# A change to a kernel

A Trainium2 kernel in raw Bass. Each change is traced through the code before it is run; then its result is given, and at the end why.

## The inputs

From the reference program:

~~~python
D_MODEL = 1024
BATCH = 1
SEQ = 256
DEPTH = 2
CTX_LEN = 256
GRID_W = 64
N_EVEN = (DEPTH + 1) // 2
N_ODD = DEPTH // 2
EPS = 1e-6
MLA_HEADS = 8
QK_NOPE = 64
QK_ROPE = 32
QK_HEAD = QK_NOPE + QK_ROPE
V_HEAD = 64
Q_LORA = 384
KV_LORA = 256
ROPE_BASE = 10000.0
Q_BLOCK = 128
FNET_GROUPS = 4
FNET_GROUP_W = 128
FNET_W = FNET_GROUPS * FNET_GROUP_W
CONF_GROUPS = 4
CONF_W = 512
CONF_WIDTH = 31
SC_W = 512
SC_WIDTH = 3
D_FF = -(-8 * D_MODEL // (3 * 256)) * 256
EVEN_KV_END = Q_LORA + KV_LORA + QK_ROPE
EVEN_IN = EVEN_KV_END + FNET_W
EVEN_MIX = MLA_HEADS * V_HEAD + FNET_W
ODD_IN = 2 * CONF_W + 3 * SC_W
ODD_MIX = CONF_W + SC_W
DEPTH_2 = 1
N_MIXERS = 2
N_MOD = 6
NORM_EPS = 1e-6
NA_HEADS = 16
NA_HEAD_DIM = D_MODEL // NA_HEADS
NA_WIN_H = 8
NA_WIN_W = 16
HY_FILTER_WIDTH = 64
HY_EMB_DIM = 33
HY_BANDS = (HY_EMB_DIM - 1) // 2
HY_SHORT_WIDTH = 3
HY_DECAY_TARGET = 1e-2
HY_SHORT_DECAY_PCT = 0.3
HY_LONG_DECAY_PCT = 1.5
D_FF_2 = 2816
FFN_CONV_WIDTH = 3
def setup_inputs(seed=0):
    out = dict(first_inputs(seed))
    for name, value in second_inputs(seed + 1).items():
        if name != "x":
            out[name + "_2"] = value
    return out
def setup_inputs(seed=0):
    import zlib
    import numpy as np
    out = dict(_drawn_inputs(seed))
    spreads = {}
    factors = {'ctx': 4.611,
     'a_q_ln_g': 8.0,
     'a_kv_ln_g': 8.0,
     'a_w_uq': 2.678,
     'a_w_uk': 2.957,
     'a_q_norm_g': 8.0,
     'a_k_norm_g': 8.0,
     'b_conf_dw_b': 8.0,
     'b_conf_ln_g': 7.388,
     'b_conf_ln_b': 8.0,
     'l0_norm1_2': 8.0,
     'l0_na_q_gain_2': 8.0,
     'l0_na_k_gain_2': 8.0,
     'l0_na_rpb_2': 8.0,
     'l0_ffn_conv_b_2': 31.669,
     'l0_norm2_2': 8.0}
    for name, (base, spread) in spreads.items():
        noise = np.random.default_rng([zlib.crc32(name.encode()), seed]).standard_normal(out[name].shape)
        drawn = base * np.exp(spread * noise) if base else spread * noise
        out[name] = jnp.asarray(drawn.astype(out[name].dtype))
    for name, factor in factors.items():
        out[name] = (out[name] * factor).astype(out[name].dtype)
    return out
~~~

## The kernel

This version passes the check below. Parts that the changes do not touch are left out, as marked.

~~~python
import math
from contextlib import ExitStack
import numpy as np
import concourse.bass as bass
from concourse import mybir
P = 128
D = 1024
KT = D // P
T = 256
F_FF = 2816
FT = F_FF // P
EPS = 1e-6
LAYERS = 3
MODS = 6 * KT
# ... lines 15 to 17 left out
NA_H, NA_D, GRID_W, WIN = 16, 64, 64, 16
ROWS = T // GRID_W
TOEP = 2 * GRID_W - 1
DRS = 2 * ROWS - 1
MASKED = -1e30
BLK = KT * P
# ... lines 24 to 26 left out
PROBS = 3
POOL_CONV = (0, 2)
TAP_RING = 8
BIASES = 4
# ... lines 31 to 46 left out
def splits_to(w):
    return w + 1 - sum(n <= w for n in WHOLE)
# ... lines 49 to 68 left out
    for w0, sums, first, cap in ((W_FF0, FF0_SUMS, 44, 96), (W_FF1, FF1_SUMS, 104, 132)):
# ... lines 70 to 108 left out
def constant_table():
# ... lines 110 to 121 left out
    inv = np.float32(10000.0) ** (-np.arange(per_axis, dtype=np.float32) / np.float32(per_axis))
# ... lines 123 to 134 left out
    norm = 1.0 / math.sqrt(T * P)
    both = np.stack([np.cos(w) * norm, -np.sin(w) * norm])
# ... lines 137 to 142 left out
def program(nc, weights, ada, xt_in, ctx1_in, ctx2_in, params_in, consts_in, rpb_in, out_t):
    fp, fr = mybir.dt.float32, mybir.dt.float32r
    ALU, ACT, AX = mybir.AluOpType, mybir.ActivationFunctionType, mybir.AxisListType
    MUL, ADD, SUB = ALU.mult, ALU.add, ALU.subtract
    ctx = ExitStack()
    with ctx:
        def sb(name, shape, dt=fp):
            return ctx.enter_context(nc.sbuf_tensor(name, shape, dt))
        def sem(name):
            return ctx.enter_context(nc.semaphore(name))
        w_raw = sb("w_raw", [P, RING, BLK])
        w_hi = sb("w_hi", [P, RING, BLK], fr)
# ... lines 155 to 162 stand in the diff
        mods = sb("mods", [P, LAYERS, MODS, 2])
        gain = sb("gain", [P, KT])
        eps = sb("eps", [P, 1])
        stat = sb("stat", [P, N_STAT])
        eps_q = sb("eps_q", [P, 1])
        eps_h = sb("eps_h", [P, 1])
        warmed = sb("warmed", [P, 1])
        ada_s = sb("ada_s", [P, 4 * P])
        o_unit = ada_s[:].rearrange("p (b t) -> p b t", b=2)
        big = sb("big", [P, 24 * 256])
# ... lines 173 to 178 left out
        work = sb("work", [P, (PROBS + 4) * 512])
# ... lines 180 to 184 left out
        act_f = work[:, 0:512].rearrange("p (b t) -> p b t", b=2)
        gate_f = work[:, 512:1024].rearrange("p (b t) -> p b t", b=2)
# ... lines 187 to 189 left out
        bank = [ctx.enter_context(nc.psum_tensor(f"bank{i}", [P, 2 * T], fp)) for i in range(8)]
# ... lines 191 to 193 left out
        def cc(name, lo=0, hi=None):
# ... lines 195 to 219 left out
        bias = sb("bias", [P, BIASES, GRID_W, DRS])
        cond_row = [bias[:].rearrange("p b c d -> p (b c d)")[:, 0:D], cc("dft_n")]
        in_ada = a_raw[:].rearrange("p s b -> p (s b)")[:, 0:IN_ADA * GRID_W * DRS]\
            .rearrange("p (h c d) -> p h c d", h=IN_ADA, c=GRID_W)
        def bias_of(h):
            s = h % BIAS_HOMES
            return bias[:, s] if s < BIASES else in_ada[:, s - BIASES]
        nsq = work[:, 0:1024].rearrange("p (b t) -> p b t", b=2)
# ... lines 228 to 233 stand in the diff
        a_loaded = [sem(f"a_loaded{i}") for i in range(AGRP)]
        fourth_loaded = [sem(f"fourth_group_loaded{i}") for i in range(AGRP)]
        hi_done, split_done, w_used = sem("w_hi_done"), sem("w_split_done"), sem("w_used")
        a_used = sem("ada_block_used")
        full = [sem(f"bank{i}_full") for i in range(8)]
        cs_ready, mod_ready, gain_ready = sem("cond_ready"), sem("mods_ready"), sem("gain_ready")
        const_ready, pads_ready = sem("const_ready"), sem("pads_ready")
# ... lines 241 to 248 left out
        tmp_ready, hhi_ready, hlo_ready = sem("norm_scaled"), sem("h_hi_ready"), sem("h_lo_ready")
        x_updated = sem("x_updated")
# ... lines 251 to 265 left out
        bias_ready, bias_used = sem("bias_masked"), sem("bias_used")
        ff_act, ff_mul, ff_hi, ff_lo = sem("ff_activated"), sem("ff_product"), sem("ff_hi"), sem("ff_lo")
        ff_pad, ff_cv = sem("ff_padded"), sem("ff_convolved")
        pT_other = sem("probT_ready_by_vector")
# ... lines 270 to 275 stand in the diff
                made_count[b] += 1
                made = (full[b], made_count[b])
            tiles[name] = (b, made, last_taken[b])
            last_taken[b] = taken
        def used(w):
            return (w_used, w + 1)
# ... lines 282 to 287 stand in the diff
            n = row_place(g)
            place_tile(("rows", g), 2 if n in (1, 3) else 6, (ada_copied, n + 1), (a_used, AGRP * (n + 1)))
            place_tile(("columns", g), (3, 4)[n % 2] if n < 4 else 6, (mod_ready, n + 1), (ada_turned, n + 1))
        def place_cond(n, banks):
            for half in range(2):
                place_tile(("cond", n, half), banks[half], (cond_copied, 2 * n + half + 1))
# ... lines 294 to 301 left out
        place_tile(("inv", "ql"), 6, (ltmp_ready, QL_T))
        place_stat("kv", 7)
        place_tile(("inv", "kv"), 4, (ltmp_ready, QL_T + KVL_T))
# ... lines 305 to 315 left out
            place_tile(("inv", "mk", h), 4 + h % 2, (head_ready, h + 1))
# ... lines 317 to 339 left out
                place_tile(("inv", 5), 6, (tmp_ready, KT * 6))
# ... lines 341 to 344 left out
                place_tile(("up", layer, s), 4 + s, (ff_mul, FT * (layer + 1) + s + 1), used(-1))
# ... lines 346 to 358 left out
            place_tile(("inv", "conf", half), 5, (cn_ready, half + 1))
# ... lines 360 to 383 left out
            place_tile(("gate", s), 6 + s, (ff_pad, FT), used(-1))
# ... lines 385 to 389 left out
        def wait_tile(eng, name):
            b, made, _ = tiles[name]
            eng.wait_ge(*made)
            return bank[b]
        def row_of(n):
            return 4 * (n // 4) + 2 * (n % 2) + n // 2 % 2
        def full_of(name):
            return full[tiles[name][0]]
        def wait_mods(eng, groups):
            eng.wait_ge(mod_ready, rows_before(groups))
# ... lines 400 to 406 stand in the diff
            if n == 5:
                return ctx_sq, k + 1
            return sq_ready, KT * (n - (n > 5)) + k + 1
# ... lines 410 to 414 left out
        def _(sp):
            def load_w(w, s):
                if w - RING in WHOLE:
                    sp.wait_ge(w_used, w - RING + 1)
                elif w >= RING:
                    sp.wait_ge(split_done, splits_to(w - RING))
# ... lines 421 to 440 left out
            sp.dma_start(xT[:], xt_in).then_inc(s_x, 16)
# ... lines 442 to 453 left out
            for pair in range(KT // 2):
                tiles_of = slice(2 * pair, 2 * pair + 2)
                sp.wait_ge(x_updated, 5 * KT + 2 * pair + 2)
                sp.dma_start(out_t[:, tiles_of, :], xT[:, tiles_of, :]).then_inc(stored, 16)
            sp.wait_ge(stored, 16 * KT // 2)
        @block.gpsimd
        def _(pool):
# ... lines 461 to 469 left out
            def add_squares(n):
                v = sq_of(n)
                for k in range(1, POOLED[n]):
                    pool.wait_ge(*squared(n, k))
                    nc.gpsimd.tensor_tensor(v[:, 0, :], v[:, 0, :], v[:, k, :], ADD).then_inc(added, 1)
# ... lines 475 to 477 left out
            def mask_bias(h):
                pool.wait_ge(b_loaded[h % BIAS_HOMES], 16 * (h // BIAS_HOMES + 1))
                nc.gpsimd.tensor_tensor(bias_of(h), bias_of(h), cc("mask").unsqueeze(2).broadcast_to([P, GRID_W, DRS]),
                                        ADD).then_inc(bias_ready, 1)
# ... lines 482 to 491 left out
            for m, (g, k) in enumerate(POOL_TAPS):
# ... lines 493 to 498 left out
                nc.gpsimd.tensor_tensor(cacc[:, g, :], first, tap[:, m % TAP_RING, :], ADD).then_inc(pool_taps, 1)
                if k == POOL_K - 1:
                    pool.wait_ge(pool_taps, added_to(m))
                    pool.wait_ge(base_ready, POOL_CONV.index(g) + 1)
                    nc.gpsimd.tensor_tensor(cacc[:, g, :], cacc[:, g, :], ccen[:, g, :], ADD).then_inc(pool_taps, 1)
# ... lines 504 to 522 left out
        def _(act):
            hi_next = [0]
            steps = [0]
            def split_hi(w, s, turn):
                act.wait_ge(w_loaded[s], 16 * turn)
                if not isinstance(w, int) or w >= RING:
                    act.wait_ge(w_used, w - (RING - 1))
                nc.scalar.copy(w_hi[:, s, :], w_raw[:, s, :]).then_inc(hi_done, 1)
# ... lines 531 to 546 left out
            def ada_copy(g):
# ... lines 548 to 550 left out
                nc.scalar.copy(ada_s[:], b[:, :]).then_inc(ada_copied, 1)
            def cond_copy(n, halves=range(2)):
                for half in halves:
                    b = wait_tile(act, ("cond", n, half))
                    nc.scalar.copy(cond_row[n][:, half * 512:(half + 1) * 512], b[:, :]).then_inc(cond_copied, 1)
            def square(n, k):
# ... lines 557 to 561 left out
                if src == "x" and upd:
                    act.wait_ge(x_updated, KT * (upd - 1) + k + 1)
# ... lines 564 to 566 left out
            def norm_root(n):
                act.wait_ge(const_ready, 3)
                root(("norm", n), D)
            def shift(n, k):
                _, c0, col, layer, which = NORMS[n]
                act.wait_ge(tmp_ready, KT * n + k + 1)
                sh = mods[:, layer, 3 * KT * which + k, col:col + 1]
                nc.scalar.activation(h_hi[:, k, c0:c0 + T], tmp[:, k, :], ACT.Identity, bias=sh).then_inc(hhi_ready, 1)
# ... lines 575 to 594 stand in the diff
                if n >= PROBS:
                    act.wait_ge(full_of((name, "tr", n - PROBS)), tiles[name, "tr", n - PROBS][1][1])
                nc.scalar.activation(prob[:, n % PROBS, :], b[:, :], ACT.Exp, bias=nmax[:, n:n + 1],
                                     scale=query_scale(n), accum_out=rsum[:, n:n + 1]).then_inc(exp_ready, 1)
            def attention(name, heads, at0, o0, query_scale, w_next, begun=0):
# ... lines 600 to 608 left out
                def out_copied(p):
# ... lines 610 to 612 left out
                    nc.scalar.copy(o_unit[:, p % 2, :], b[:, 0:T]).then_inc(o_copied, 1)
                def out_hi(p):
                    act.wait_ge(o_normed, at0 // 4 + p + 1)
                    nc.scalar.copy(h_hi[:, p, 0:T], o_unit[:, p % 2, :]).then_inc(o_hi, 1)
# ... lines 617 to 633 left out
            def ffn(layer):
                w0, g0 = (W_FF0, W_FF1, W_FF2)[layer], FT * layer
                split_to(w0 + LEAD - 1)
                def turn(i, splits_on=True, more=True):
                    def hi(j, on=True):
                        if on:
                            split_hi(3 * 2 * i + (w0 + j), (w0 + j) % RING, i + ((w0 + j) // RING + 1))
                    def activate(s):
                        b = tiles[("up", layer, s)][0]
                        if layer < 2:
                            act.wait_ge(w_used, 6 * i + (w0 + 2 * s + 2))
                            nc.scalar.activation(act_f[:, s, :], bank[b][:, 0:T], ACT.Silu).then_inc(ff_act, 1)
                        else:
# ... lines 647 to 652 stand in the diff
                        nc.scalar.activation(act_f[:, s, :], cv[:, s, 2, :], ACT.Gelu, bias=taps[:, s, 3:4])\
                            .then_inc(ff_act, 1)
                    def high(s):
                        act.wait_ge(ff_mul, 2 * i + (g0 + s + 3))
                        nc.scalar.copy(g_hi[:, s, :], gate_f[:, s, :]).then_inc(ff_hi, 1)
                    hi(4)
                    hi(5)
                    if layer < 2 and i == 0:
# ... lines 661 to 679 stand in the diff
                    turn(FT // 2 - 1, splits_on=False)
                hi_next[0] = w0 + 3 * FT + (LEAD if layer else 2)
            act.wait_ge(s_par, 16)
            nc.scalar.activation(cs[:].rearrange("p l k c -> p (l k c)"), pc("c", 0, LAYERS * KT * 2), ACT.Silu)\
# ... lines 684 to 703 left out
            def query_hi(k):
                act.wait_ge(ltmp_ready, k + 1)
                nc.scalar.copy(q_hi[k], tmp[:, 4 + k, :]).then_inc(lhi_ready, 1)
            for j in range(N_IN0):
# ... lines 708 to 730 left out
                else:
                    dst, n = ((cq[:, j, :], T) if j < 3 else (fu[:, j - 3, :], T) if j < 7 else (ckv[:, j - 7, :], 2 * T))
                    nc.scalar.copy(dst, b[:, 0:n]).then_inc(lat_ready, 1)
# ... lines 734 to 737 left out
            for g in range(FN_T):
                b = wait_tile(act, ("dft1", g))
                nc.scalar.copy(f1[:, g, :, :].rearrange("p u c -> p (u c)"), b[:, :]).then_inc(f1_ready, 1)
# ... lines 741 to 744 left out
            def fourier_hi(g):
                b = wait_tile(act, ("dft2", g))
                nc.scalar.copy(h_hi[:, 4 + g, 0:T], b[:, 0:T]).then_inc(o_hi, 1)
# ... lines 748 to 754 left out
            for t in range(4):
                b = wait_tile(act, ("v0", t))
                nc.scalar.copy(vals0[:, t, :], b[:, :]).then_inc(v_ready, 1)
# ... lines 758 to 841 left out
            def row_root(i):
                c0, c1 = STATS["qk", i]
                act.wait_ge(rows_summed, i + 1)
                nc.scalar.activation(stat[:, c0:c1], stat[:, c0:c1], ACT.Sqrt, bias=(eps if i < 8 else eps_h)[:],
                                     scale=1.0 / NA_D if i < 8 else 1.0).then_inc(root_ready, 1)
            def head_copy(i):
# ... lines 848 to 850 left out
                nc.scalar.activation(dst, b[:, :].rearrange("p (f t) -> p f t", f=4), ACT.Copy,
                                     scale=pc("na_k" if i < 8 else "na_q")).then_inc(head_ready, 1)
            def value_copy(half, t):
                b = wait_tile(act, ("v2", half, t))
                nc.scalar.copy(vals[:, t, half * 512:(half + 1) * 512], b[:, :]).then_inc(v_ready, 1)
# ... lines 856 to 876 left out
        def _(dve):
# ... lines 878 to 883 left out
            def split_lo(w, s, splits):
                dve.wait_ge(hi_done, splits)
                nc.vector.tensor_tensor(w_lo[:, s, :], w_raw[:, s, :], w_hi[:, s, :].bitcast(fp), SUB)\
                    .then_inc(split_done, 1)
# ... lines 888 to 893 left out
            def ada_take(g):
# ... lines 895 to 899 left out
                nc.vector.tensor_tensor(dst, bank_of[:, 0:2 * AGRP].rearrange("p (m c) -> p m c", c=2),
                                        b.unsqueeze(2).broadcast_to([P, AGRP, 2]), ADD).then_inc(mod_ready, 1)
            sums_next, bias_next = [0], [0]
            flat_mods = mods[:].rearrange("p l m c -> p (l m) c")
            def add_mod_biases(n):
                while bias_next[0] < n:
# ... lines 906 to 908 left out
                    nc.vector.tensor_tensor(of_group, of_group, pc("ada_b", AGRP * g, AGRP), ADD).then_inc(sum_mods, 1)
# ... lines 910 to 923 left out
            def invert(name):
                c0, c1 = STATS[name]
                dve.wait_ge(root_ready, STAT_ORDER.index(name) + 1)
                nc.vector.reciprocal(stat[:, c0:c1], stat[:, c0:c1]).then_inc(inv_ready, 1)
            def norm_gain(n):
                src, c0, col, layer, which = NORMS[n]
                m0 = 3 * KT * which
                if n == 1:
                    invert(("norm", 1))
# ... lines 933 to 939 stand in the diff
                else:
                    wait_mods(dve, MOD_GROUPS[n])
# ... lines 942 to 950 stand in the diff
                src, c0, col, layer, which = NORMS[n]
                m0 = 3 * KT * which
                dve.wait_ge(hhi_ready, KT * n + k + 1)
                nc.vector.scalar_tensor_tensor(
                    out=h_lo[:, k, c0:c0 + T], in0=tmp[:, k, :], scalar=mods[:, layer, m0 + k, col:col + 1],
                    in1=h_hi[:, k, c0:c0 + T].bitcast(fp), op0=ADD, op1=SUB).then_inc(hlo_ready, 1)
            def norm(n):
                norm_gain(n)
                norm_tiles(n, 0, KT)
# ... lines 960 to 970 left out
            def maximum(name, n):
                b = wait_tile(dve, (name, "sc", n))
                if name == "na":
# ... lines 974 to 976 left out
                    m0 = 3 + 2 * t
# ... lines 978 to 982 left out
                    if t == 1:
                        dve.sem_inc(bias_used, 1)
# ... lines 985 to 991 left out
            def attention(name, heads, at0, o0, w_next):
# ... lines 993 to 1002 left out
                def out_normed(p):
                    b = wait_tile(dve, (name, "o", p))
                    dve.wait_ge(o_copied, at0 // 4 + p + 1)
                    nc.vector.tensor_tensor(o_unit[:, p % 2, :], o_unit[:, p % 2, :], b[:, T:2 * T], MUL).then_inc(o_normed, 1)
# ... lines 1007 to 1029 left out
                if name == "na":
                    turned(2 * heads - 1)
                out_lo(heads // 2 - 2)
                out_normed(heads // 2 - 1)
# ... lines 1034 to 1043 stand in the diff
                                                   op0=MUL, op1=ADD).then_inc(x_updated, 1)
            def ffn(layer):
                w0, g0 = (W_FF0, W_FF1, W_FF2)[layer], FT * layer
                split_to(w0 + LEAD - 1)
                def turn(i, splits_on=True, more=True):
                    def lo(j, on=True):
                        if on:
                            split_lo(3 * 2 * i + (w0 + j), (w0 + j) % RING, 3 * 2 * i + splits_to(w0 + j))
                    def convolve(s):
                        at = PARAMS["ff_conv"][0]
                        nc.vector.tensor_copy(taps[:, s, :], par[:, bass.ds(8 * i + (at + 4 * s), 4)])\
                            .then_inc(dve_seq, 1)
                        dve.wait_ge(dve_seq, 2 * i + (seq[0] + s + 1))
                        dve.wait_ge(ff_pad, 2 * i + (s + 1))
                        nc.vector.tensor_scalar(cv[:, s, 0, :], gpad[:, s, 0:T], taps[:, s, 0:1], None, MUL)\
                            .then_inc(ff_cv, 1)
                        for m in (1, 2):
                            dve.wait_ge(ff_cv, 6 * i + (3 * s + m))
                            nc.vector.scalar_tensor_tensor(out=cv[:, s, m, :], in0=gpad[:, s, m:m + T],
                                                           scalar=taps[:, s, m:m + 1], in1=cv[:, s, m - 1, :],
                                                           op0=MUL, op1=ADD).then_inc(ff_cv, 1)
                    def product(s):
                        b = tiles[("up", layer, s)][0]
                        half = T if layer < 2 else 0
                        if layer == 2:
                            dve.wait_ge(w_used, 6 * i + (w0 + 2 * s + 2))
                        dve.wait_ge(ff_act, 2 * i + (g0 + s + 1))
                        nc.vector.tensor_tensor(gate_f[:, s, :], act_f[:, s, :], bank[b][:, half:half + T], MUL)\
                            .then_inc(ff_mul, 1)
                    def low(s):
# ... lines 1074 to 1079 stand in the diff
                    if layer == 1 and i == 3:
                        norm_gain(5)
                    lo(4)
                    lo(5)
                    if sums > 1:
                        sum_mod_blocks(1)
                    if layer == 1 and i >= 3:
                        scale(5, i - 3)
# ... lines 1088 to 1103 left out
                    if layer == 1 and i >= 3:
                        shift_low(5, i - 3)
                    lo(8, splits_on and more)
                    lo(9, splits_on and more)
                    if sums > 2 or sums == 1:
                        sum_mod_blocks(1)
                if layer < 2:
                    for i in range(FT // 2):
# ... lines 1112 to 1118 stand in the diff
                    seq[0] += FT
                lo_next[0] = w0 + 3 * FT + (LEAD if layer else 2)
                wait_mods(dve, 12 * (layer + 1))
                for j in range(KT):
                    b, made, _ = tiles["acc", layer, j // 2]
# ... lines 1124 to 1127 left out
                    nc.vector.scalar_tensor_tensor(out=xT[:, j, :], in0=bank[b][:, (j % 2) * T:(j % 2 + 1) * T],
                                                   scalar=mods[:, layer, 5 * KT + j, 0:1], in1=xT[:, j, :],
                                                   op0=MUL, op1=ADD).then_inc(x_updated, 1)
            nc.vector.memset(bank[6][:, :], 0.0).then_inc(ada_cleared, 1)
            nc.vector.memset(bank[2][:, :], 0.0).then_inc(ada_cleared, 1)
            dve.sem_inc(ff_mul, 2)
# ... lines 1134 to 1157 left out
            def query_lo(k):
                dve.wait_ge(lhi_ready, k + 1)
                nc.vector.tensor_tensor(q_lo[k], tmp[:, 4 + k, :], q_hi[k].bitcast(fp), SUB).then_inc(llo_ready, 1)
            for j in range(N_IN0):
# ... lines 1162 to 1171 left out
                if j == 7:
                    dve.wait_ge(hlo_ready, 2 * KT)
                    inv = wait_tile(dve, ("inv", "ql"))
                    for k in range(QL_T):
                        nc.vector.scalar_tensor_tensor(out=tmp[:, 4 + k, :], in0=cq[:, k, :], scalar=pc("q_ln", k),
                                                       in1=inv[:, 0:T], op0=MUL, op1=MUL).then_inc(ltmp_ready, 1)
# ... lines 1178 to 1194 left out
            inv = wait_tile(dve, ("inv", "kv"))
            for k in range(KVL_T):
                nc.vector.scalar_tensor_tensor(
                    out=tmp[:, 2 * k:2 * k + 2, :].rearrange("p a t -> p (a t)"), in0=ckv[:, k, :],
                    scalar=pc("kv_ln", k), in1=inv[:, :], op0=MUL, op1=MUL).then_inc(ltmp_ready, 1)
            for k in range(KVL_T):
                dve.wait_ge(lhi_ready, QL_T + k + 1)
                nc.vector.tensor_tensor(h_lo[:, 2 * k:2 * k + 2, T:2 * T], tmp[:, 2 * k:2 * k + 2, :],
                                        h_hi[:, 2 * k:2 * k + 2, T:2 * T].bitcast(fp), SUB).then_inc(llo_ready, 1)
# ... lines 1204 to 1235 left out
            for h in range(MLA_H):
                inv = wait_tile(dve, ("inv", "mk", h))
# ... lines 1238 to 1317 left out
            def conf_normed(half):
                g = 2 * half
                inv = wait_tile(dve, ("inv", "conf", half))
# ... lines 1321 to 1328 left out
            for j in range(N_IN1):
# ... lines 1330 to 1345 left out
                elif j >= 16:
                    g = j - 16
                    b = wait_tile(dve, ("in1", j))
                    nc.vector.tensor_tensor(sacc[:, g, :], b[:, 0:T], sacc[:, g, :], MUL).then_inc(sc_out, 1)
# ... lines 1350 to 1384 left out
            def row_sums(i):
                c0, c1 = STATS["qk", i]
                dve.wait_ge(row_sq, i + 1)
                nc.vector.tensor_reduce(stat[:, c0:c1], nsq[:, i % 2, :].rearrange("p (h d) -> p h d", d=NA_D), AX.X,
                                        ADD).then_inc(rows_summed, 1)
            def row_scale(i):
# ... lines 1391 to 1397 left out
                nc.vector.tensor_tensor(rows_of[:, i % 4, :].rearrange("p (h d) -> p h d", d=NA_D),
                                        b[:, :].rearrange("p (h d) -> p h d", d=NA_D),
                                        stat[:, c0:c1].unsqueeze(2).broadcast_to([P, 8, NA_D]), MUL).then_inc(row_scaled, 1)
            for s in range(N_QKV):
# ... lines 1402 to 1405 left out
                if s in SQUARED:
                    for i in SQUARED[s]:
                        row_sums(i)
                    for i in SQUARED[s]:
# ... lines 1410 to 1417 stand in the diff
            def split3(out, a_hi, a_lo, b_hi, b_lo, start, stop):
                nc.tensor.matmul(out, a_hi, b_hi, start=start, stop=False)
                nc.tensor.matmul(out, a_hi, b_lo, start=False, stop=False)
                return nc.tensor.matmul(out, a_lo, b_hi, start=False, stop=stop)
            def wtile(w, c0, n):
                return w_hi[:, w % RING, c0:c0 + n], w_lo[:, w % RING, c0:c0 + n]
            def split_ready(w):
                pe.wait_ge(split_done, splits_to(w))
# ... lines 1426 to 1471 left out
            def norm_sums(n, part=slice(None)):
                order = sum_order(n)
                b = bank[tiles["sum", ("norm", n)][0]]
                for k in order[part]:
                    if k == order[0]:
                        write_tile(pe, ("sum", ("norm", n)))
                    if k:
                        pe.wait_ge(*squared(n, k))
                    else:
                        pe.wait_ge(added, sum(POOLED[m] - 1 for m in SQ_ORDER[:SQ_ORDER.index(n) + 1]))
                    for t in range(2):
                        ins = nc.tensor.matmul(b[:, t:t + 1], sq_of(n)[:, k, t * P:(t + 1) * P], ones,
                                               start=(k == order[0] and t == 0), stop=(k == order[-1] and t == 1))
                    if k == order[-1]:
                        ins.then_inc(full_of(("sum", ("norm", n))), 1)
            def norm_spread(n):
                pe.wait_ge(inv_ready, STAT_ORDER.index(("norm", n)) + 1)
                c0 = STATS["norm", n][0]
                spread(("inv", n), [column(c0), column(c0 + 1)])
# ... lines 1491 to 1493 left out
            def norm(n, rows=None):
                early, late = ((slice(0, -1), slice(-1, None)) if n in (2, 4, 7) else (slice(0, 0), slice(0, None)))
                norm_sums(n, early)
                if rows:
                    ada_rows(rows, range(2))
                else:
                    hold_clock(6, 3)
                norm_sums(n, late)
                if n == 2:
                    norm_sums(5)
                elif rows:
                    ada_rows(rows, range(2, 4))
                else:
                    hold_clock(6, 2)
                norm_spread(n)
                if rows:
                    ada_rows(rows, range(2 if n == 2 else 4, KT))
                else:
                    hold_clock(6, 6)
            def project(name, w, rhs, n, after_norm=None, between={}):
                b = write_tile(pe, name)
                split_ready(w)
                for k in range(KT):
                    if k in between:
                        between[k]()
                    if after_norm is not None:
                        pe.wait_ge(hlo_ready, KT * after_norm + k + 1)
                    a = wtile(w, k * P, P)
                    ins = split3(b[:, 0:n], a[0], a[1], rhs(h_hi, k), rhs(h_lo, k), k == 0, k == KT - 1)
                ins.then_inc(w_used, 1)
            def project_four(names, w, rhs, order, ready, between={}):
                banks = [write_tile(pe, name) for name in names]
                for k in order:
# ... lines 1527 to 1529 left out
                    for j, b in enumerate(banks):
                        if k == order[0]:
                            split_ready(w + j)
                        a = wtile(w + j, k * P, P)
                        ins = split3(b[:, 0:T], a[0], a[1], rhs(h_hi, k), rhs(h_lo, k), k == order[0], k == order[-1])
# ... lines 1535 to 1541 stand in the diff
                return h[:, k, 0:T]
            def scores(name, rows, j):
                for n in (2 * j, 2 * j + 1):
                    b = write_tile(pe, (name, "sc", n))
# ... lines 1546 to 1549 left out
            def attention(name, heads, at0, rows, values, values_ready, begun):
                def turn(n):
                    b = write_tile(pe, (name, "tr", n))
                    pe.wait_ge(exp_ready, at0 + n + 1)
                    for kt in range(4):
                        ins = nc.tensor.transpose(b[:, kt * P:(kt + 1) * P], prob[:, n % PROBS, kt * P:(kt + 1) * P],
                                                  ident)
                    ins.then_inc(full_of((name, "tr", n)), 1)
# ... lines 1558 to 1605 left out
            def ffn(layer):
                w0, g0 = (W_FF0, W_FF1, W_FF2)[layer], FT * layer
                def turn(i):
                    def up(s):
                        b = tiles[("up", layer, s)][0]
                        pe.wait_ge(ff_mul, 2 * i + (g0 + s + 1))
                        write_tile(pe, ("up", layer, s))
                        if layer == 2:
                            write_tile(pe, ("gate", s))
# ... lines 1615 to 1628 stand in the diff
                        for e in range(2):
# ... lines 1630 to 1636 stand in the diff
                        pe.wait_ge(ff_lo, 2 * i + (g0 + s + 1))
                    def down_tile(s, j, start=False, stop=False):
                        if start and s == 0 and j % 2 == 0:
                            write_tile(pe, ("acc", layer, j // 2))
                        b = bank[tiles[("acc", layer, j // 2)][0]]
                        a = wtile(w0 + 4 + s, j * P, P)
                        return split3(b[:, (j % 2) * T:(j % 2 + 1) * T], a[0], a[1], g_hi[:, s, :], g_lo[:, s, :],
# ... lines 1644 to 1647 left out
                    for s in range(2):
# ... lines 1649 to 1653 left out
                        ins.then_inc(w_used, 1)
# ... lines 1655 to 1664 left out
            def first_products(ks):
                for k in ks:
                    pe.wait_ge(hlo_ready, k + 1)
                    for j in range(2):
# ... lines 1669 to 1674 left out
                        if k == KT - 1:
                            ins.then_inc(w_used, 1)
# ... lines 1677 to 1839 left out
            def project_whole(name, w):
# ... lines 1841 to 1846 left out
                ins.then_inc(w_used, 1)
# ... lines 1848 to 1862 left out
            def qkv_block(w, ts, part, release=True, after=None):
                split_ready(w)
                for e in range(2):
                    k = 2 * part + e
                    if after is not None:
                        pe.wait_ge(hlo_ready, KT * after + k + 1)
# ... lines 1869 to 1876 left out
                if release:
                    ins.then_inc(w_used, 1)
# ... lines 1879 to 1885 left out
            pe.wait_ge(hlo_ready, 6 * KT)
# ... lines 1887 to 1912 left out
                    pe.wait_ge(head_ready, MLA_H + 10)
                    scores("na", head_rows, 0)
                qkv_block(W_QKV + s, [(("v2", 1, t), t) for t in range(4)], s - 20)
                turn_rows(s)
# ... lines 1917 to 1923 stand in the diff
    def across(at, m, tiles=None):
        n = m.shape[1] // P
        w[at:at + n] = m.reshape(KT, P, n, P).transpose(2, 1, 0, 3).reshape(n, P, BLK)
    def ffn(at, w1, w3, w2):
        b = w[at:at + 3 * FT].reshape(FT // 2, 6, P, BLK)
        for e, m in enumerate((w1, w3)):
            up = m.reshape(KT, P, FT // 2, 2, P).transpose(2, 3, 1, 0, 4).reshape(FT // 2, 2, P, BLK)
# ... lines 1931 to 1945 left out
    a, gate, sb_, scc, sx = np.split(i["b_w_in"][0], 5, axis=1)
# ... lines 1947 to 1955 left out
    up = i["l0_ffn_w_up_2"]
# ... lines 1957 to 2017 left out
~~~

## The check

Each version is built for the chip and then run in the instruction-level simulator with its race detector on. The run must end, and the outputs must be finite and agree with the reference within bounds. A version can fail by a data race, a semaphore race, a deadlock, NaN or inf, wrong values, a read of memory that it has not written, or a refusal by the build. The simulator fills memory that was never written with NaN and refuses most reads of bytes that still belong to an earlier tile.

## Change 1, to the kernel above

~~~diff
--- before.py
+++ after.py
@@ -155,8 +155,8 @@
         w_lo = sb("w_lo", [P, RING, BLK], fr)
         a_raw = sb("a_raw", [P, AGRP, BLK])
         xT = sb("xT", [P, KT, T])
-        h_hi = sb("h_hi", [P, KT, 2 * T], fr)
-        h_lo = sb("h_lo", [P, KT, 2 * T], fr)
+        h_hi = sb("h_hi", [P, KT, 2 * T + 2], fr)
+        h_lo = sb("h_lo", [P, KT, 2 * T + 2], fr)
         par = sb("par", [P, N_PARAMS])
         con = sb("con", [P, N_CONSTS])
         cs = sb("cs", [P, LAYERS, KT, 2])
@@ -228,6 +228,13 @@
         rows_of = work[:, 1024:3072].rearrange("p (b t) -> p b t", b=4)
         gpad = vals[:, 0, 0:2 * (T + 2)].rearrange("p (b t) -> p b t", b=2)
         taps = sb("taps", [P, 2, 4])
+        SCALED = T + 2
+        s_hi = [h_hi[:, k, T:T + SCALED] for k in range(KT)]
+        s_lo = [h_lo[:, k, T:T + SCALED] for k in range(KT)]
+        inv_row = work[:, 2560:2816]
+        gate_scaled = [work[:, 2816:3072], work[:, 3072:3328]]
+        up_scaled = [work[:, 3328:3584], big[:, 1024:1280]]
+        shift_cols = sb("shift_cols", [P, 4])
         s_par, s_con, s_x, s_ctx = sem("params_loaded"), sem("selectors_loaded"), sem("x_loaded"), sem("ctx_loaded")
         s_tab = sem("tables_loaded")
         w_loaded = [sem(f"w_loaded{i}") for i in range(RING)]
@@ -270,6 +277,8 @@
         dve_seq, act_seq = sem("dve_step"), sem("act_step")
         stored = sem("stored")
         acc_done = sem("down_bank_done")
+        s_hi_ready, s_lo_ready, inv_copied = sem("scaled_x_hi"), sem("scaled_x_lo"), sem("inverse_row_copied")
+        first_scaled, cols_copied = sem("first_products_scaled"), sem("shift_columns_copied")
         tiles, last_taken, made_count = {}, [None] * 8, [0] * 8
         def place_tile(name, b, taken, made=None):
             if made is None:
@@ -282,6 +291,10 @@
         def place_stat(name, b):
             place_tile(("sum", name), b, (root_ready, STAT_ORDER.index(name) + 1))
         def place_norm(n):
+            if n == 7:
+                place_stat(("norm", n), 1)
+                place_tile(("inv", n), 2, (inv_copied, 1))
+                return
             place_stat(("norm", n), 7)
             place_tile(("inv", n), {1: 4, 6: 6}.get(n, 5), (tmp_ready, KT * (n + 1)))
         def place_rows(g):
@@ -400,7 +413,7 @@
             if sums_before(groups):
                 eng.wait_ge(sum_mods, sums_before(groups))
         NORMS = [("x", T, 0, 0, 0), ("c", 0, 1, 0, 0), ("x", T, 0, 0, 1), ("x", T, 0, 1, 0),
-                 ("x", T, 0, 1, 1), ("c", 0, 1, 2, 0), ("x", T, 0, 2, 0), ("x", T, 0, 2, 1)]
+                 ("x", T, 0, 1, 1), ("c", 0, 1, 2, 0), ("x", T, 0, 2, 0), ("x", 0, 0, 2, 1)]
         UPDATES = [0, 0, 1, 2, 3, 4, 4, 5]
         POOLED = [8, 4, 5, 4, 5, 7, 4, 5]
         def squared(n, k):
@@ -575,20 +588,33 @@
             def norm(n):
                 for k in range(KT):
                     shift(n, k)
+            def scaled_hi(k):
+                act.wait_ge(x_updated, 4 * KT + k + 1)
+                if k == 0:
+                    act.wait_ge(gain_ready, 1)
+                    m0 = 3 * KT
+                    nc.scalar.copy(h_hi[:, :, 2 * T:2 * T + 2],
+                                   mods[:, 2, m0:m0 + KT, 0:1].broadcast_to([P, KT, 2])).then_inc(s_hi_ready, 1)
+                nc.scalar.activation(s_hi[k][:, 0:T], xT[:, k, :], ACT.Copy, scale=gain[:, k:k + 1]).then_inc(s_hi_ready, 1)
             def project_out(w0, n):
                 for j in range(KT):
                     split_to(w0 + max(j + LEAD, 5))
                     if j:
                         square(n, j - 1)
+                        if n == 7:
+                            scaled_hi(j - 1)
                     if j in (1, 2, 3, 4) and n == 2:
                         square(5, 2 * j - 2)
                         square(5, 2 * j - 1)
                 warm(ACT.Sqrt)
+                if n == 7:
+                    scaled_hi(KT - 1)
                 square(n, KT - 1)
                 norm_root(n)
                 if n == 2:
                     norm_root(5)
-                norm(n)
+                if n < 7:
+                    norm(n)
             def exponential(name, at0, query_scale, n):
                 b = wait_tile(act, (name, "sc", n))
                 act.wait_ge(nmax_ready, at0 + n + 1)
@@ -647,6 +673,16 @@
                             b = tiles["gate", s][0]
                             act.wait_ge(w_used, 6 * i + (w0 + 2 * s + 1))
                             act.wait_ge(pads_ready, 1)
+                            if i == 0:
+                                nc.scalar.copy(shift_cols[:, s:s + 1], bank[b][:, T:T + 1]).then_inc(cols_copied, 1)
+                                act.wait_ge(cols_copied, 2 * s + 1)
+                                act.wait_ge(first_scaled, 2 * s + 1)
+                                nc.scalar.activation(gpad[:, s, 1:T + 1], gate_scaled[s], ACT.Identity,
+                                                     bias=shift_cols[:, s:s + 1]).then_inc(ff_pad, 1)
+                                b = tiles["up", layer, s][0]
+                                act.wait_ge(w_used, w0 + 2 * s + 2)
+                                nc.scalar.copy(shift_cols[:, 2 + s:3 + s], bank[b][:, T:T + 1]).then_inc(cols_copied, 1)
+                                return
                             nc.scalar.copy(gpad[:, s, 1:T + 1], bank[b][:, 0:T]).then_inc(ff_pad, 1)
                     def gelu(s):
                         act.wait_ge(ff_cv, 6 * i + 3 * (s + 1))
@@ -661,19 +697,28 @@
                         ada_copy((24, 27)[layer])
                     if layer == 1 and i >= 3:
                         shift(5, i - 3)
+                    after = (lambda *ks: [shift(7, k) for k in ks]) if layer == 2 and i == 0 else lambda *ks: None
                     activate(0)
+                    after(0, 1)
                     if layer == 2:
                         gelu(0)
                     hi(6, splits_on)
                     high(0)
+                    after(2)
                     hi(7, splits_on)
                     activate(1)
+                    after(3)
                     if layer == 2:
                         gelu(1)
+                    after(4)
                     high(1)
+                    after(5, 6, 7)
                     hi(8, splits_on and more)
                     hi(9, splits_on and more)
                 warm(ACT.Silu if layer < 2 else ACT.Gelu)
+                if layer == 2:
+                    b = wait_tile(act, ("inv", 7))
+                    nc.scalar.copy(inv_row, b[:, 0:T]).then_inc(inv_copied, 1)
                 for i in range(FT // 2 - (layer == 2)):
                     turn(i, more=layer or i < FT // 2 - 1)
                 if layer == 2:
@@ -933,7 +978,7 @@
                     dve.wait_ge(s_ctx, 16)
                 if n == 5:
                     dve.wait_ge(s_ctx, 32)
-                if n not in (0, 1, 5):
+                if n not in (0, 1, 5, 7):
                     invert(("norm", n))
                 if n == 5:
                     dve.wait_ge(mod_ready, len(ROW_GROUPS))
@@ -942,9 +987,24 @@
                 step(nc.vector.scalar_tensor_tensor(
                     out=gain[:], in0=mods[:, layer, m0 + KT:m0 + 2 * KT, col], scalar=1.0,
                     in1=pc("norm2" if which else "norm1", KT * layer, KT), op0=ADD, op1=MUL))
+                if n == 7:
+                    dve.sem_inc(gain_ready, 1)
+            def scaled_lo(k):
+                if k == 0:
+                    dve.wait_ge(s_hi_ready, 1)
+                    m0 = 3 * KT
+                    nc.vector.tensor_tensor(h_lo[:, :, 2 * T:2 * T + 2], mods[:, 2, m0:m0 + KT, 0:1].broadcast_to([P, KT, 2]),
+                                            h_hi[:, :, 2 * T:2 * T + 2].bitcast(fp), SUB).then_inc(s_lo_ready, 1)
+                dve.wait_ge(s_hi_ready, k + 2)
+                nc.vector.scalar_tensor_tensor(out=s_lo[k][:, 0:T], in0=xT[:, k, :], scalar=gain[:, k:k + 1],
+                                               in1=s_hi[k][:, 0:T].bitcast(fp), op0=MUL, op1=SUB).then_inc(s_lo_ready, 1)
             def scale(n, k):
                 v = ctxT if NORMS[n][0] == "c" else xT
-                inv = wait_tile(dve, ("inv", n))
+                if n == 7:
+                    dve.wait_ge(inv_copied, 1)
+                    inv = inv_row
+                else:
+                    inv = wait_tile(dve, ("inv", n))
                 nc.vector.scalar_tensor_tensor(out=tmp[:, k, :], in0=v[:, k, :], scalar=gain[:, k:k + 1],
                                                in1=inv[:, 0:T], op0=MUL, op1=MUL).then_inc(tmp_ready, 1)
             def shift_low(n, k):
@@ -1034,10 +1094,16 @@
                 out_lo(heads // 2 - 1)
             def project_out(layer, w0):
                 wait_mods(dve, 12 * layer + 6)
+                if layer == 2:
+                    norm_gain(7)
                 for j in range(KT):
                     split_to(w0 + max(j + LEAD, 5))
                     if layer == 1 and j == 6:
                         ada_take(26)
+                    if layer == 2 and j:
+                        scaled_lo(j - 1)
+                    if layer == 2 and j == 2:
+                        nc.vector.memset(gpad, 0.0).then_inc(pads_ready, 1)
                     b = wait_tile(dve, ("out", layer, j))
                     nc.vector.scalar_tensor_tensor(out=xT[:, j, :], in0=b[:, 0:T],
                                                    scalar=mods[:, layer, 2 * KT + j, 0:1], in1=xT[:, j, :],
@@ -1074,6 +1140,49 @@
                         dve.wait_ge(ff_hi, 2 * i + (g0 + s + 1))
                         nc.vector.tensor_tensor(g_lo[:, s, :], gate_f[:, s, :], g_hi[:, s, :].bitcast(fp), SUB)\
                             .then_inc(ff_lo, 1)
+                    def first_scale(s, e):
+                        b = tiles["up", layer, s][0] if e else tiles["gate", s][0]
+                        dve.wait_ge(w_used, w0 + 2 * s + e + 1)
+                        dve.wait_ge(inv_copied, 1)
+                        nc.vector.tensor_tensor((up_scaled if e else gate_scaled)[s], bank[b][:, 0:T], inv_row, MUL)\
+                            .then_inc(first_scaled, 1)
+                    def first_product(s):
+                        dve.wait_ge(cols_copied, 2 * s + 2)
+                        dve.wait_ge(first_scaled, 2 * s + 2)
+                        dve.wait_ge(ff_act, g0 + s + 1)
+                        nc.vector.scalar_tensor_tensor(out=gate_f[:, s, :], in0=up_scaled[s], scalar=shift_cols[:, 2 + s:3 + s],
+                                                       in1=act_f[:, s, :], op0=ADD, op1=MUL).then_inc(ff_mul, 1)
+                    def normed(*ks):
+                        for k in ks:
+                            scale(7, k)
+                            if k > 1:
+                                shift_low(7, k - 2)
+                    if layer == 2 and isinstance(i, int) and i == 0:
+                        lo(4)
+                        lo(5)
+                        first_scale(0, 0)
+                        normed(0, 1)
+                        convolve(0)
+                        first_scale(0, 1)
+                        first_product(0)
+                        normed(2)
+                        lo(6)
+                        low(0)
+                        normed(3)
+                        first_scale(1, 0)
+                        normed(4)
+                        convolve(1)
+                        lo(7)
+                        first_scale(1, 1)
+                        first_product(1)
+                        normed(5)
+                        low(1)
+                        normed(6, 7)
+                        shift_low(7, 6)
+                        shift_low(7, 7)
+                        lo(8)
+                        lo(9)
+                        return
                     sums = (FF0_SUMS, FF1_SUMS)[layer][i] if layer < 2 else 0
                     if layer < 2 and i == 1:
                         ada_take((24, 27)[layer])
@@ -1112,7 +1221,8 @@
                         turn(i, more=layer or i < FT // 2 - 1)
                     add_mod_biases(sums_next[0] // AGRP)
                 else:
-                    with dve.Fori(0, FT // 2 - 1) as i:
+                    turn(0)
+                    with dve.Fori(1, FT // 2 - 1) as i:
                         turn(i)
                     turn(FT // 2 - 1, splits_on=False)
                 if layer == 2:
@@ -1410,8 +1520,8 @@
                         row_scale(i)
             attention("na", NA_H, 16, 16, W_OUT2)
             project_out(2, W_OUT2)
-            nc.vector.memset(gpad, 0.0).then_inc(pads_ready, 1)
-            norm(7)
+            scaled_lo(KT - 1)
+            invert(("norm", 7))
             ffn(2)
         @block.tensor
         def _(pe):
@@ -1535,7 +1645,7 @@
                         if k == order[-1]:
                             ins.then_inc(w_used, 1)
             def both(h, k):
-                return h[:, k, :]
+                return h[:, k, 0:2 * T]
             def xs(h, k):
                 return h[:, k, T:2 * T]
             def mixed(h, k):
@@ -1615,14 +1725,32 @@
                         ws = [w0 + 2 * s + e for e in range(2)]
                         outs = [bank[b][:, e * T:(e + 1) * T] if layer < 2 else bank[b][:, 0:T] if e
                                 else bank[tiles["gate", s][0]][:, 0:T] for e in range(2)]
+                        rhs = xs if layer < 2 else mixed
+                        if layer == 2 and isinstance(i, int) and i == 0:
+                            for e in range(2):
+                                pe.wait_ge(split_done, splits_to(ws[e]))
+                                out = bank[b if e else tiles["gate", s][0]][:, 0:SCALED]
+                                for k in range(KT):
+                                    if s == 0 and e == 0:
+                                        if k == KT - 1:
+                                            norm_sums(7)
+                                        pe.wait_ge(s_lo_ready, k + 2)
+                                    if s == 0 and e == 1 and k == 4:
+                                        norm_spread(7)
+                                    a = wtile(ws[e], k * P, P)
+                                    ins = split3(out, a[0], a[1], s_hi[k], s_lo[k], k == 0, k == KT - 1)
+                                ins.then_inc(w_used, 1)
+                            return
+                        if layer == 2 and isinstance(i, int) and i == 1 and s == 0:
+                            pe.wait_ge(hlo_ready, 8 * KT)
                         if isinstance(i, int) and i == 0 and s == 0:
                             pe.wait_ge(split_done, splits_to(ws[1]))
                             for k in range(KT):
-                                pe.wait_ge(hlo_ready, KT * (2, 4, 7)[layer] + k + 1)
+                                pe.wait_ge(hlo_ready, KT * (2, 4)[layer] + k + 1)
                                 for e in range(2):
                                     a = wtile(ws[e], k * P, P)
-                                    ins = split3(outs[e], a[0], a[1], xs(h_hi, k), xs(h_lo, k),
-                                                 k == 0 and (e == 0 or layer == 2), k == KT - 1 and (e == 1 or layer == 2))
+                                    ins = split3(outs[e], a[0], a[1], xs(h_hi, k), xs(h_lo, k), k == 0 and e == 0,
+                                                 k == KT - 1 and e == 1)
                                     if k == KT - 1:
                                         ins.then_inc(w_used, 1)
                             return
@@ -1630,7 +1758,7 @@
                             pe.wait_ge(split_done, 6 * i + splits_to(ws[e]))
                             for k in range(KT):
                                 a = wtile(ws[e], k * P, P)
-                                ins = split3(outs[e], a[0], a[1], xs(h_hi, k), xs(h_lo, k), k == 0, k == KT - 1)
+                                ins = split3(outs[e], a[0], a[1], rhs(h_hi, k), rhs(h_lo, k), k == 0, k == KT - 1)
                             ins.then_inc(w_used, 1)
                     def down_ready(s):
                         pe.wait_ge(split_done, 6 * i + splits_to(w0 + 4 + s))
@@ -1917,7 +2045,6 @@
             pe.wait_ge(head_ready, MLA_H + UNITS)
             attention("na", NA_H, 16, head_rows, lambda h, kt: vals[:, kt, h * NA_D:(h + 1) * NA_D], 12, 1)
             project_out(2, W_OUT2)
-            norm(7)
             ffn(2)
 def pack_weights(i):
     w = np.zeros((N_W, P, BLK), np.float32)
~~~

### Trace

1. The hunks, in order:
- `h_hi`, `h_lo`: rows grow from 512 to 514 floats, 64 bytes more per partition each.
- New views: `s_hi`/`s_lo` are columns 256:514; `inv_row`, `gate_scaled`, `up_scaled[0]` lie in `work` 2560:3584; `up_scaled[1]` is `big` 1024:1280. `shift_cols` is 16 bytes.
- Five new semaphores.
- `place_norm(7)`: sums to bank 1, inverse to bank 2, released by `inv_copied`.
- `NORMS[7]` column start goes from T to 0.
- ACT: `scaled_hi`, a special first gate turn, `shift(7,k)` inside turn 0, the inverse copied to `inv_row`.
- DVE: early `norm_gain(7)`, `scaled_lo`, earlier `gpad` memset, a hand-ordered turn 0, loop from 1.
- PE: `both` sliced to 2T, 258-column first products, `norm_sums(7)` and `norm_spread(7)` inside them, later turns on `mixed`, `norm(7)` removed.

2. Is the algebra the same? The old input was x·gain·inv + shift. The new product is W·(x·gain) in 256 columns and W·shift in column 256. DVE multiplies the former by `inv_row`; ACT adds `shift_cols` as bias on the gate, and `first_product` adds it on the up side before multiplying by `act_f`. The shift rows are `m0 = 3 * KT`, as `shift` uses for which=1. The algebra agrees.

3. Operand legality. 258 fp32 columns are 1032 bytes, inside one 2 KiB bank. `first_scale` reads one PSUM tensor and one SBUF tensor, so the Trainium skill's limit of one PSUM input per VectorE instruction holds; `inv_row` exists for that. ACT.Copy with a column scale already stands in `head_copy`.

4. Is the early split fed? `scaled_hi(k)` waits `x_updated` at 32+k+1, the value of UPDATES 5. At k=0 it waits `gain_ready`, raised after `norm_gain(7)`'s `step`; the body of `step` is left out. `s_hi_ready` reaches 1 for the shift columns, then k+2; `scaled_lo(k)` waits k+2. `s_lo_ready` likewise is 1 plus k+1, and PE waits k+2: 2 at k=0, 9 at k=7. All match.

5. Does the early memset of `gpad` hit `vals` while attention reads it? It stands at j=2, after DVE has met `("out", 2, 0)` and `("out", 2, 1)`. Matmuls complete in program order, and those follow the value products, so the reads are over. `pads_ready >= 1` precedes ACT's write to `gpad`.

6. Deadlock around the norm? PE's first gate runs k=0..6, then `norm_sums(7)`, then k=7. ACT runs `scaled_hi(7)`, `square(7,7)`, `norm_root(7)`. DVE runs `scaled_lo(7)`, then `invert`. PE then does the up product to k=4 and `norm_spread(7)`, which needs `inv_ready`. ACT's `wait_tile(("inv", 7))` follows; `hi(4)` feeds DVE's `lo(4)`. No engine waits on something behind itself.

7. Turn 0 counts, s=0. `w_used` gives w0+1 and w0+2. ACT copies the gate column (`cols_copied` 1), needs `first_scaled` 1, writes `gpad`, copies the up column (2). DVE: `first_scale(0,0)`, scales 0 and 1, `convolve(0)`, `first_scale(0,1)` (2), `first_product(0)` after `gelu(0)`; `ff_mul` becomes 47, which `high(0)` requires.

8. Turn 0 counts, s=1. `cols_copied` 3 and 4, `first_scaled` 3 and 4. `shift_low(7,2)` inside `normed(4)` needs `after(2)`, issued before `activate(1)`. `gelu(1)` follows `after(3)`, for which `scale(7,3)` was issued. `shift_low(7,4)` needs `after(4)`, before `high(1)`. The last are `shift_low(7,6)` and `(7,7)`, after `after(5, 6, 7)`. No cycle appears, and `hlo_ready` ends at 64.

9. Who else uses the `work` ranges? `rows_of` covers 1024:3072 before attention. The scratch writes follow the out projection, so PE's order retires earlier readers. The places of `cv`, `g_hi`, `tmp` and the squares are left out, as are the other uses of `big` 1024:1280.

10. Are ACT and DVE kept apart on the gate bank? ACT: `nc.scalar.copy(shift_cols[:, s:s + 1], bank[b][:, T:T + 1])` after `w_used >= w0 + 2 * s + 1` and `pads_ready`. DVE: `first_scale(s, 0)` reads `bank[b][:, 0:T]` of the same tile after the same `w_used` value and `inv_copied`. The first wait on `cols_copied` by DVE is in `first_product`, later. ACT waits on `first_scaled` only after its column copy. So nothing orders the two reads.

11. Does a neighbour order them indirectly? For s=0, DVE's `lo(5)` waits on ACT's `hi(5)`, but ACT's column copy stands after `hi(5)`. For s=1, DVE's `low(0)` waits on `high(0)`; ACT's gate copy follows `high(0)`, `after(2)` and `hi(7)`, while DVE's `lo(7)` stands after `first_scale(1, 0)`. Both may be released together by `w_used = w0+3`. Bank 7, all quadrants, is open to both.

12. And the up banks? `convolve(0)` waits `ff_pad`, raised before the up column copy, so `first_scale(0, 1)` on bank 4 is also unordered with that copy; bank 5 repeats it for s=1. The Trainium skill's PSUM page says two engines on one bank and quadrant collide even when both only read and the columns are disjoint, with wrong data for the readers. In the printed passing code, shared banks are chained, as by `o_copied` before `out_normed` and `ff_act` before `product`.

13. Does PE's second turn see finished `h_lo`? The wait `hlo_ready >= 8 * KT` is emitted only under `isinstance(i, int) and ... i == 1`. PE's turn loop is left out: an unrolled loop emits it, a runtime loop from 1 would not. That stays undecided.

14. PE's reuse of the up and gate banks in turn 1 waits `ff_mul` 47; `first_product(0)` waits both `cols_copied` 2 and `first_scaled` 2, so the writes are ordered. The acc tile in bank 2 waits `inv_copied`.

15. Weighing: counts, algebra and deadlock close. What stays open is the unordered pair of readers on banks 4 to 7, a bank conflict by the stated rule, met in turn 0 of the last FFN. Whether the detector reports two reads is the main doubt; if it does not, a pass is likely. The forecast is a race of the bank-conflict kind.

Verdict before the run: it fails with a data race (chance of passing: 45 in 100).

### Result

The version failed with a data race.

~~~text
PsumBankConflict: PSUM bank conflict (core 0): DVE READ(bank6) and the earlier Activation READ(bank6) both use PSUM bank 6, partitions 0-31, and nothing orders them: the earlier instruction is Activation instruction #747 and engine DVE is only synchronized with Activation instructions through #746.
Prior Instruction I-3065 : ACT TensorCopy wait:S[pads_ready]>=1 out=[dt.float32@shift_cols_set:[[4, 128], [1, 1]]] in=[dt.float32@bank6_set+256:[[512, 128], [1, 1]]]  update:S[shift_columns_copied]++1
Current Instruction I-5512 : DVE TensorTensor wait:S[inverse_row_copied]>=1 out=[dt.float32@work_set+2816:[[3584, 128], [1, 256]]] in=[dt.float32@bank6_set:[[512, 128], [1, 256]], dt.float32@work_set+2560:[[3584, 128], [1, 256]]] op=AluOpType.mult  update:S[first_products_scaled]++1
~~~

## Trying a fix

Step 10 found it and step 12 found its twin. ACT #747, I-3065, is the `shift_cols` copy of column 256 of bank 6; I-5512 is `first_scale(0, 0)`, whose only knowledge of ACT reaches #746. Each `first_scale(s, e)` needs its own column copy counted first, on banks 4 to 7.

~~~diff
--- before.py
+++ after.py
@@ -1144,4 +1144,5 @@
                         b = tiles["up", layer, s][0] if e else tiles["gate", s][0]
                         dve.wait_ge(w_used, w0 + 2 * s + e + 1)
+                        dve.wait_ge(cols_copied, 2 * s + e + 1)
                         dve.wait_ge(inv_copied, 1)
                         nc.vector.tensor_tensor((up_scaled if e else gate_scaled)[s], bank[b][:, 0:T], inv_row, MUL)\
~~~

ACT raises `cols_copied` in the order gate 0, up 0, gate 1, up 1, so the thresholds 1 to 4 match the four reads. No cycle forms: each gate copy precedes ACT's wait on `first_scaled`, and each up copy needs only the gate's scaling. For s=1, `hi(7)`, `high(0)` and `after(2)` are fed by earlier DVE work. The risk left is a fault hidden so far, such as step 13's `hlo_ready` wait or an overlap in `work` or `big`. Chance of passing: 75 in 100.

The patched version passed the check.

The run confirms that one wait removes the reported conflict; no run tested the wait for banks 4, 5 and 7 alone, and the patched version was not run on a chip. It cures the fault: each ACT column copy now completes before DVE scales that bank. Given up is the overlap of the two reads. In the forecast, "each up copy needs only the gate's scaling" is false: it also waits for `w_used`.

## Why change 1 failed

The rule that decides the case is in the message and in the Trainium skill's PSUM page: two engines on one bank and quadrant at once collide, reads included. Before the change, the last FFN's gate tile was read by ACT alone and its up tile by DVE alone, so neither bank had a second reader to order.

A run on the chip could give wrong results when the reads overlap: the page reports `PSUM_COLLISION` and wrong data for colliding readers. The overlap itself is not run on a chip.

The trace in hindsight. The forecast before the run was right. Steps 10 and 11 decided it, and they hold. The message settles step 15's doubt, since the detector reports two reads.

Step 12's second place, the up banks 4 and 5, is a fault of the same kind by the stated rule, but the run stopped at bank 6. In the patched version the added wait orders those reads too. Step 13 stays open on PE's left-out loop; the passing result shows only that the check found nothing there. Steps 4 and 9 also left points to unprinted lines, and step 14's acc tile in bank 2 rests on such lines without saying so.

To carry over. When a change lets a second engine read part of a PSUM tile, look for a semaphore chain between the two engines' accesses to that bank and quadrant, even if both only read disjoint columns; a common wait on the producer orders neither against the other.
